# A change to a kernel

A Trainium2 kernel in Tile. Each change is traced through the code before it is run; then its result is given, and at the end why.

## The inputs

From the reference program:

~~~python
D_MODEL = 1024
BATCH = 1
SEQ = 1024
DEPTH = 1
D_MIX = 1024
GDN_HEADS = 4
GDN_HEAD_DIM = 128
GDN_WIDTH = 512
GDN_CONV = 4
GDN_CHUNK = 64
DSA_HEADS = 4
DSA_HEAD_DIM = 64
DSA_WIDTH = 256
DSA_Q_RANK = 256
DSA_KV_RANK = 128
IDX_HEADS = 4
IDX_DIM = 64
DSA_TOPK_MAX = 256
Q_BLOCK = 128
CONV_CH = 256
CONV_WIDTH = 31
MEM_LEN = 256
XA_HEADS = 4
XA_HEAD_DIM = 128
XA_WIDTH = 512
D_FF = 4 * D_MODEL
EPS = 1e-6
IN_SPLITS = (3 * GDN_WIDTH, GDN_WIDTH, GDN_HEADS, GDN_HEADS,
             DSA_Q_RANK, DSA_KV_RANK, IDX_DIM, IDX_HEADS, 2 * CONV_CH)
N_IN = 3 * GDN_WIDTH + GDN_WIDTH + 2 * GDN_HEADS + DSA_Q_RANK + DSA_KV_RANK + IDX_DIM + IDX_HEADS + 2 * CONV_CH
kernel_name = "hybrid_gdn_dsa_conformer_block"
~~~

The reference program's inputs, by name, type and shape:

~~~text
x: float32 [1, 1024, 1024]
mem: float32 [1, 256, 1024]
norm_mix: float32 [1, 1024]
w_in: float32 [1, 1024, 3020]
gdn_conv: float32 [1, 4, 1536]
gdn_a_log: float32 [1, 4]
gdn_dt_bias: float32 [1, 4]
gdn_norm: float32 [1, 128]
dsa_w_qb: float32 [1, 256, 256]
dsa_w_qi: float32 [1, 256, 256]
dsa_w_kvb: float32 [1, 128, 128]
dsa_q_norm: float32 [1, 64]
dsa_k_norm: float32 [1, 64]
conv_dw: float32 [1, 31, 256]
conv_dw_b: float32 [1, 256]
conv_ln_g: float32 [1, 256]
conv_ln_b: float32 [1, 256]
w_out: float32 [1, 1024, 1024]
norm_mem: float32 [1024]
norm_cross: float32 [1, 1024]
xa_wq: float32 [1, 1024, 512]
xa_wkv: float32 [1, 1024, 1024]
xa_q_norm: float32 [1, 128]
xa_k_norm: float32 [1, 128]
xa_wo: float32 [1, 512, 1024]
norm_mlp: float32 [1, 1024]
mlp_w1: float32 [1, 1024, 4096]
mlp_w2: float32 [1, 4096, 1024]
~~~

## The kernel

This version passes the check below. Parts that the changes do not touch are left out, as marked.

~~~python
from contextlib import ExitStack
import concourse.bass as bass
import concourse.tile as tile
from concourse import mybir
from concourse._compat import with_exitstack
from concourse.masks import make_identity
import concourse._compat as _compat
def _warn_once_fixed(msg, *args, **kwargs):
    kwargs.pop("level", None)
    pass
_compat.warn_once_per_call_stack = _warn_once_fixed
_compat.log.warn_once_per_call_stack = _warn_once_fixed
# ... lines 13 to 19 left out
BF = mybir.dt.bfloat16
I32 = mybir.dt.int32
# ... lines 22 to 24 left out
OP = mybir.AluOpType
# ... lines 26 to 28 left out
P = 128
T = 1024
D = 1024
NT = T // P
KT = D // P
H = 4
EPS = 1e-6
NEG = -1e30
W0 = 10
FF = 4096
GF = 1024
def sb_pool(tc, name, **kw):
    return tc.tile_pool(name=name, reuse_waits="tile", **kw)
class Block:
# ... lines 43 to 50 left out
    def setup(self):
        self.stage = ""
        tc, nc, ctx = self.tc, self.nc, self.ctx
        self.consts = ctx.enter_context(tc.tile_pool(name="consts", bufs=1))
        self.small = ctx.enter_context(tc.tile_pool(name="small", bufs=2))
# ... lines 56 to 62 left out
    def weave(self, *threads):
        live = [[0.0, i, r, g, self.stage] for i, (g, r) in enumerate(threads)]
        while live:
            e = min(live, key=lambda x: (x[0], x[1]))
            self.stage = e[4]
            c = next(e[3], None)
            e[4] = self.stage
            if c is None:
                live.remove(e)
            else:
                e[0] += c / e[2]
                yield c
    @staticmethod
    def seq(*gens):
        for g in gens:
            yield from g
    @staticmethod
    def some(gen, n, total=False):
        got = 0
        for c in gen:
            yield c
            got += c if total else 1
            if got >= n:
                return
    @staticmethod
    def drain(gen):
        for _ in gen:
            pass
    def psum(self, g):
        self.pss.close()
        self.ps = self.pss.enter_context(self.tc.tile_pool(name=f"ps{g}", bufs=1, space=PSUM, reuse_waits="tile"))
        self.gbanks = g
    def mm_ps(self, shape, name="mm"):
        own = self.gbanks and self.stage in ("gp", "gi", "gs", "gn", "xq", "xp")
        t = self.ps.tile([P, 512], F32, name=f"{self.stage}_{name}", tag="mg" if own else "mm",
                         bufs=self.gbanks if own else 8 - self.gbanks)
        n = 1
        for d in shape[1:]:
            n *= d
        t = t[:, :n]
        if len(shape) == 3:
            t = t.rearrange("p (a b) -> p a b", a=shape[1])
        if len(shape) == 4:
            t = t.rearrange("p (a b c) -> p a b c", a=shape[1], b=shape[2])
        return t
    def mm3(self, out, l, r, start, stop, on=False):
        mm = self.nc.tensor.matmul
        mm(out, l[0], r[0], start=start, stop=False, skip_group_check=on)
        mm(out, l[0], r[1], start=False, stop=False, skip_group_check=on)
        mm(out, l[1], r[0], start=False, stop=stop, skip_group_check=on)
# ... lines 113 to 116 left out
    def split(self, hi, lo, src):
        self.nc.scalar.copy(hi, src)
        self.nc.vector.tensor_sub(lo, src, hi.bitcast(F32))
    def rsqrt(self, ss, n, scale, eps, name, pool=None):
        V = self.nc.vector
# ... lines 122 to 125 left out
        V.tensor_scalar(x, ss, scale, eps, op0=OP.mult, op1=OP.add)
        V.tensor_scalar(i, x.bitcast(I32), 1, None, op0=OP.logical_shift_right)
# ... lines 128 to 132 left out
        V.scalar_tensor_tensor(y1, t, 2.38924456 * 0.703952253 * k, y, op0=OP.add, op1=OP.mult)
        V.tensor_mul(t, y1, y1)
        V.scalar_tensor_tensor(s, t, 1.0 / k ** 2, x, op0=OP.mult, op1=OP.mult)
        V.scalar_tensor_tensor(t, s, 10.0 / 3, s, op0=OP.subtract, op1=OP.mult)
        r = (pool or self.small).tile([P, n], F32, name=name + "_y")
        V.scalar_tensor_tensor(r, t, 5.0, y1, op0=OP.add, op1=OP.mult)
        return r
    def unit(self, pool, src, a, b, lo_eng=None, hi_act=False, raw_bufs=2, bufs=2, tag="w", cap=1024, rpool=None,
# ... lines 141 to 146 left out
        nc.sync.dma_start(raw[:, :n].rearrange("p (a b) -> p a b", a=a), src)
        if hi_act:
            nc.scalar.copy(hi[:, :n], raw[:, :n])
        else:
            nc.gpsimd.tensor_scalar(hi[:, :n], raw[:, :n], 1.0, 0.0, op0=OP.mult, op1=OP.add)
        (lo_eng or nc.gpsimd).tensor_sub(lo[:, :n], raw[:, :n], hi[:, :n].bitcast(F32))
        return (hi[:, :n].rearrange("p (a b) -> p a b", a=a), lo[:, :n].rearrange("p (a b) -> p a b", a=a))
    def rms_rows(self, pool, x, tag, bufs=2):
        y = pool.tile([P, D], F32, name=tag + "_y", bufs=bufs)
        ss = self.small.tile([P, 1], F32, name=tag + "_ss")
        self.nc.scalar.activation(y, x, AF.Square, accum_out=ss)
# ... lines 158 to 160 left out
    def rows_T(self, y, hi, lo):
        for g in range(2):
# ... lines 163 to 165 left out
            self.split(hi(g), lo(g), pt)
    def mem_norm(self, wu, mp, yp):
        self.stage = "mem"
        nc, A = self.nc, self.A
        ys = []
        for t in range(2):
            x = wu.tile([P, D], F32, name="wraw", bufs=2)
            nc.sync.dma_start(x, A["mem"][0, t * P:(t + 1) * P, :])
            y, r = self.rms_rows(yp, x, "mem")
            nc.scalar.activation(y, x, AF.Copy, scale=r)
# ... lines 176 to 182 stand in the diff
                k = g * 2 + i
                for t in range(2):
                    nc.tensor.transpose(pt[:, i, t], ys[t][:, k * P:(k + 1) * P], self.ident)
            for i in range(2):
                k = g * 2 + i
                src = pt[:, i].rearrange("p t c -> p (t c)")
                hi = self.mT[0][:, k]
                nc.scalar.activation(hi, src, AF.Copy, scale=self.gmc[:, k:k + 1])
                nc.vector.scalar_tensor_tensor(self.mT[1][:, k], src, self.gmc[:, k:k + 1], hi.bitcast(F32),
                                               op0=OP.mult, op1=OP.subtract)
            yield 0.9
    def mem_stage(self, wu, mp):
        nc, A, mT = self.nc, self.A, self.mT
# ... lines 196 to 198 left out
        gq = self.row_bc(mp, A["xa_q_norm"], P, "gq")
        gk = self.row_bc(mp, A["xa_k_norm"], P, "gk")
        gg = mp.tile([P, P], F32, name="gqk")
        nc.vector.scalar_tensor_tensor(gg, gq, 128.0 ** -0.5, gk, op0=OP.mult, op1=OP.mult)
        kn = {}
        def keys(g):
            pt = self.mm_ps([P, 2, 2, P])
            for h in range(2):
                for t in range(2):
                    nc.tensor.transpose(pt[:, h, t], kn[g][:, t, h], self.ident)
            kt = [mp.tile([P, 2, 256], F32R, name=f"kvt{i}") for i in range(2)]
            self.split(kt[0], kt[1], pt.rearrange("p h t c -> p h (t c)"))
            for i in range(2):
                nc.sync.dma_start(self.kT_d[i, :, 2 * g:2 * g + 2], kt[i].bitcast(F32))
        for g in range(4):
            self.stage = "mkv"
            ps = [self.mm_ps([P, 256]) for t in range(2)]
            for u in range(2):
                w = self.unit(wu, wkv[:, u * 4:u * 4 + 4, g * 256:(g + 1) * 256], 4, 256)
                for t in range(2):
                    for i in range(4):
                        k = u * 4 + i
                        sl = slice(t * P, (t + 1) * P)
                        self.mm3(ps[t], (mT[0][:, k, sl], mT[1][:, k, sl]), (w[0][:, i, :], w[1][:, i, :]),
# ... lines 223 to 240 stand in the diff
                for t in range(2):
                    self.split(vt[0][:, t], vt[1][:, t], ps[t])
                for i in range(2):
                    nc.sync.dma_start(self.v_d[i, :, :, (g - 2) * 256:(g - 1) * 256], vt[i].bitcast(F32))
            if g >= 2:
                keys(g - 2)
            yield 0.4
    def norm_small(self, np_, wu, hT, CQ, CK, ga, pw):
# ... lines 249 to 254 left out
        self.stage = "n1"
# ... lines 256 to 258 left out
        for u in range(4):
            w.append(self.unit(np_, wv[:, 2 * u:2 * u + 2, 2048:2508], 2, 460, bufs=4, tag="ws", cap=2 * 460,
                               rpool=wu, rtag="wraw", rcap=1024, hi_act=True, lo_eng=nc.vector if u % 2 == 0 else None))
            if u < 2:
                load(u + 1)
        pwk = self.prep_weights(pw, wu)
        for i in range(NT + 5):
            t = i
            if t < NT:
# ... lines 268 to 270 left out
                x = xs.pop(t)
# ... lines 272 to 274 left out
            if 0 <= t < NT:
                self.stage = "n1"
                sl = slice(t * P, (t + 1) * P)
                self.rows_T(ys.pop(t), *((lambda q, m=m: m[:, q * 4:q * 4 + 4, sl]) for m in hT))
            t = i - 2
            if 0 <= t < NT:
                self.stage = "small"
                sl = slice(t * P, (t + 1) * P)
                ps = self.mm_ps([P, 460])
                for k in range(KT):
                    self.mm3(ps, (hT[0][:, k, sl], hT[1][:, k, sl]),
                             (w[k // 2][0][:, k % 2, :], w[k // 2][1][:, k % 2, :]), k == 0, k == KT - 1)
# ... lines 287 to 292 left out
            if 0 <= t < NT:
                self.stage = "small"
                sl = slice(t * P, (t + 1) * P)
# ... lines 296 to 312 left out
    def gates(self, ga, pool):
        self.stage = "gate"
        nc, A, C = self.nc, self.A, self.consts
# ... lines 316 to 328 left out
        nc.gpsimd.affine_select(ut, ut, pattern=[[1, P]], compare_op=OP.is_ge, fill=0.0, base=0,
                                channel_multiplier=-1)
# ... lines 331 to 337 left out
        nc.scalar.activation(e, e, AF.Exp, scale=-1.0)
        nc.scalar.activation(e, e, AF.Ln, bias=1.0)
# ... lines 340 to 364 left out
    def prep_weights(self, pool, wu):
# ... lines 366 to 373 left out
        kv = pool.tile([P, NT, P], F32, name="pkv")
        ss = pool.tile([P, NT, 5], F32, name="pss")
        return wq, wkv, kv, ss
    def prep_tile(self, pool, pw, CQ, ck, t):
        nc = self.nc
        wq, wkv, kv, ss = pw
        sl = slice(t * P, (t + 1) * P)
        ps = self.mm_ps([P, 384])
# ... lines 382 to 394 left out
        pt = self.mm_ps([P, H, P])
# ... lines 396 to 401 left out
    def prep_keys(self, pool, pw):
        nc, A = self.nc, self.A
        kv, ss = pw[2:]
        gc = pool.tile([P, 2], F32, name="gqc")
        for j, nm in enumerate(("dsa_q_norm", "dsa_k_norm")):
            for s in range(2):
                src = A[nm]
                nc.sync.dma_start(gc[s * 64:(s + 1) * 64, j:j + 1],
                                  bass.AP(tensor=src.tensor, offset=src.offset, ap=[[1, 64], [1, 1]]))
        G = pool.tile([P, 1], F32, name="gqkc")
# ... lines 412 to 414 left out
        for n in range(2):
            ts = slice(n * 4, n * 4 + 4)
            VS = pool.tile([P, 4, P], F32R, name="QAp", bufs=2)
# ... lines 418 to 420 left out
            kn = pool.tile([P, 4, 2, 64], F32, name="qd", bufs=2)
# ... lines 422 to 426 left out
            KA = [pool.tile([P, 4, P], F32R, name="QAp", bufs=2) for _ in range(2)]
# ... lines 428 to 442 left out
    def idx_scores(self, pool, w, CQ, CK, SC, done):
        self.stage = "idx"
        nc = self.nc
        hi, lo = w
        for n in range(1, -1, -1):
            QS = []
            for h in range(H):
                sl = slice(n * 512, (n + 1) * 512)
                ps = self.mm_ps([P, 512])
                for k in range(2):
                    lh = [x[:, k, h].rearrange("p a b -> p (a b)") for x in (hi, lo)]
                    self.mm3(ps, lh, (CQ[0][:, k, sl], CQ[1][:, k, sl]), k == 0, k == 1)
                q = pool.tile([P, 512], F32R, name="QS", bufs=5)
                nc.scalar.copy(q, ps)
                nc.vector.tensor_sub(q[64:], ps[64:], q[64:].bitcast(F32))
                QS.append(q)
            yield 5.2
            for b in range(4 * n + 3, max(4 * n, 2) - 1, -1):
                K = (b + 1) * P
                q = slice((b - 4 * n) * P, (b - 4 * n + 1) * P)
                for g0 in range(0, K, 512):
                    w = min(512, K - g0)
                    for h in range(H):
                        ps = self.mm_ps([P, 512])
                        pv = ps[:, :w]
                        nc.tensor.matmul(pv, QS[h][:, q], CK[0][:, g0:g0 + w], start=True, stop=False)
                        nc.tensor.matmul(pv, QS[h][:, q], CK[1][:, g0:g0 + w], start=False, stop=True)
                        dst = SC[b][:, g0:g0 + w]
                        if h == 0:
                            nc.vector.tensor_scalar(dst, pv, 0.0, self.wsc[:, b, 0:1], op0=OP.max, op1=OP.mult)
                        else:
                            r = pool.tile([P, 512], F32, name="relu", bufs=2)
                            nc.scalar.activation(r[:, :w], pv, AF.Relu, scale=self.wab[:, b, h:h + 1])
                            nc.vector.scalar_tensor_tensor(dst, r[:, :w], self.wsg[:, b, h:h + 1], dst,
                                                           op0=OP.mult, op1=OP.add)
                d = SC[b][:, K - P:K]
                nc.gpsimd.affine_select(d, d, pattern=[[-1, P]], compare_op=OP.is_ge, fill=-3e38, base=0,
                                        channel_multiplier=1)
                self.stage = "topk"
                done(b)
                self.stage = "idx"
                yield K / 512 * 1.7
    def topk_key(self, pool, SC, HI, LO, b):
        V = self.nc.vector
        K = (b + 1) * P
        k32 = pool.tile([P, T], I32, name="k32", tag="kc", bufs=1)[:, :K]
        sb = SC[b].bitcast(I32)
        V.tensor_scalar(k32, sb, 31, 0x7FFFFFFF, op0=OP.arith_shift_right, op1=OP.bitwise_and)
        V.tensor_tensor(k32, k32, sb, op=OP.bitwise_xor)
        V.tensor_copy(HI[b], k32.bitcast(I16)[:, 1::2])
        self.nc.scalar.copy(LO[b], k32.bitcast(U16)[:, 0::2])
    def topk(self, pool, SC, HI, LO, NEGM):
# ... lines 495 to 578 stand in the diff
    def proj(self, w, hT, n):
        sl = slice(n * 512, (n + 1) * 512)
        ps = self.mm_ps([P, 512])
        for k in range(KT):
            self.mm3(ps, [x[:, k] for x in w], (hT[0][:, k, sl], hT[1][:, k, sl]), k == 0, k == KT - 1)
        return ps
    def z_gate(self, wu, wp, hT):
        self.stage = "z"
        nc = self.nc
        self.gz_d = self.dram.tile([NT, P, H, P], F32, name="gz_d")
        for h in range(H):
            w = self.unit128(wu, 1536 + h * P)
            for n in range(2):
# ... lines 592 to 594 left out
                nc.gpsimd.tensor_scalar(z, z, self.gnc, 0.0, op0=OP.mult, op1=OP.add)
# ... lines 596 to 598 left out
    def taps(self, pool):
        self.stage = "taps"
        nc, A, C = self.nc, self.A, self.consts
        rows = pool.tile([121, P], F32, name="taprows")
        nc.sync.dma_start(rows[0:48, :], A["gdn_conv"][0].rearrange("j (i p) -> (j i) p", p=P))
        nc.sync.dma_start(rows[48:110, :], A["conv_dw"][0].rearrange("j (i p) -> (j i) p", p=P))
        nc.sync.dma_start(rows[110:112, :], A["conv_dw_b"].rearrange("o (i p) -> (o i) p", p=P))
        nc.sync.dma_start(rows[112:113, :], A["gdn_norm"])
        nc.sync.dma_start(rows[113:121, :], A["norm_mem"].rearrange("(i p) -> i p", p=P))
        pt = self.mm_ps([P, 121])
        nc.tensor.transpose(pt, rows, self.ident[0:121, 0:121])
# ... lines 610 to 617 stand in the diff
    def ug_stage(self, wu, wp, hT, Y):
        self.stage = "ug"
        nc = self.nc
        for c in range(2):
            th = []
            for o in (2764, 2508):
                w = self.unit128(wu, o + c * P)
                for n in range(2):
                    ps = self.proj(w, hT, n)
                    if o == 2764:
# ... lines 628 to 635 stand in the diff
        nc = self.nc
        self.qkv_d = self.dram.tile([NT, P, 12, P], F32, name="qkv_d")
        for i in range(12):
            w = self.unit128(wu, i * P)
            xb = wp.tile([P, T + 3], F32, name="xb", bufs=2)
            nc.gpsimd.memset(xb[:, 0:3], 0.0)
            for n in range(2):
                ps = self.proj(w, hT, n)
                nc.scalar.copy(xb[:, 3 + n * 512:3 + (n + 1) * 512], ps)
                yield 5.2
            acc = wp.tile([P, T], F32, name="acc", bufs=2)
            tmp = wp.tile([P, T], F32, name="xtap", bufs=1)
            for d, x, j in ((acc, xb[:, 3:], 3), (tmp, xb[:, 0:T], 0)):
                nc.scalar.activation(d, x, AF.Copy, scale=self.cw[:, j, i:i + 1])
            nc.gpsimd.tensor_add(acc, acc, tmp)
            for d in range(1, 3):
                nc.vector.scalar_tensor_tensor(acc, xb[:, 3 - d:3 - d + T], self.cw[:, 3 - d, i:i + 1], acc,
                                               op0=OP.mult, op1=OP.add)
# ... lines 654 to 656 left out
    def gdn_norms(self, pool):
        self.stage = "gn"
        nc, C = self.nc, self.consts
        V = nc.vector
        ss = C.tile([P, NT, 2 * H], F32, name="qkss")
        for n in range(NT):
            x = pool.tile([P, 2 * H, P], F32, name="gnx", bufs=2)
            nc.sync.dma_start(x, self.qkv_d[n, :, 0:2 * H, :])
            for i in range(2):
                pt = self.mm_ps([P, H, P])
                for h in range(H):
                    nc.tensor.transpose(pt[:, h], x[:, i * H + h], self.ident)
                for h in range(H):
                    nc.scalar.activation(pt[:, h], pt[:, h], AF.Square, accum_out=ss[:, n, i * H + h:i * H + h + 1])
            yield 0.9
        r = self.rsqrt(ss.rearrange("p n i -> p (n i)"), 64, 1.0, EPS, "rg", C).rearrange("p (n i) -> p n i", i=2 * H)
        self.rk = r[:, :, H:]
        self.gk, self.nb, self.f = (C.tile([P, NT, H], F32, name=x) for x in ("gk", "nb", "of"))
        V.tensor_mul(self.gk, self.rk, self.nbeta)
        V.tensor_mul(self.nb, self.rk, self.nbexp)
# ... lines 677 to 700 stand in the diff
            self.nc.vector.tensor_scalar(r, r, 0.5, None, op0=OP.mult)
            self.cln.append(r)
    def conv_norm(self, pool, thp):
        self.stage = "cv"
        nc = self.nc
        V, G = nc.vector, nc.gpsimd
        acc, (lg, lb) = self.cacc, self.cln
        pts = []
        mv = self.small.tile([P, NT, 2], F32, name="cmv")
        for t in range(NT):
            if t % 2 == 0:
                pts.append(self.mm_ps([P, 2, 256]))
            pt = pts[-1][:, t % 2]
            for c in range(2):
                nc.tensor.transpose(pt[:, c * P:(c + 1) * P], acc[c][:, t * P:(t + 1) * P], self.ident)
            st = self.small.tile([P, 6], F32, name="cst")
            V.bn_stats(st, pt)
            V.bn_aggr(mv[:, t], st)
            if t % 4 == 3:
# ... lines 720 to 726 stand in the diff
            V.tensor_mul(yc, yc, lg[:, None, :].to_broadcast([P, 4, 256]))
            G.tensor_add(yc, yc, lb[:, None, :].to_broadcast([P, 4, 256]))
            th = thp.tile([P, 4, 256], F32, name="cth", tag="mem_y", bufs=2)
            nc.scalar.activation(th, yc, AF.Tanh)
            V.scalar_tensor_tensor(yc, th, 1.0, yc, op0=OP.add, op1=OP.mult)
            nc.sync.dma_start(self.yc_d[n * 4:n * 4 + 4].rearrange("t p c -> p t c"), yc)
            if "yc" in self.dumps:
                nc.sync.dma_start(self.dumps["yc"][:, n * 4:n * 4 + 4, :], yc)
            yield 1.0
    def gdn_consts(self, pool):
# ... lines 737 to 740 left out
        for k in range(4, 7):
            w = 2 ** k
            m = pool.tile([P, P], I32, name=f"mask{k}")
# ... lines 744 to 747 left out
            nc.gpsimd.affine_select(mv, ov, pattern=[[-2 * w, nbk], [0, w]], compare_op=OP.is_ge, fill=0.0,
                                    base=-w, channel_multiplier=1)
            nc.gpsimd.affine_select(mv, mv, pattern=[[2 * w, nbk], [0, w]], compare_op=OP.is_ge, fill=0.0,
                                    base=2 * w - 1, channel_multiplier=-1)
            self.masks[k] = m
        self.Z = {}
        for k in range(4, 7):
            z = pool.tile([P, H, P], F32, name=f"Z{k}")
            nc.gpsimd.tensor_copy(z, self.ident[:, None, :].to_broadcast([P, H, P]))
            self.Z[k] = z
    def block_mask(self, pool):
# ... lines 759 to 761 left out
        nc.gpsimd.affine_select(bm, bm, pattern=[[-16, 8], [0, 16]], compare_op=OP.is_ge, fill=0.0, base=0,
                                channel_multiplier=1)
        nc.gpsimd.affine_select(bm, bm, pattern=[[16, 8], [0, 16]], compare_op=OP.is_ge, fill=0.0, base=15,
                                channel_multiplier=-1)
# ... lines 766 to 769 left out
    def col(t4):
        return t4.rearrange("p (h o) -> p h o", o=1).to_broadcast([P, H, P])
    def blk_view(self, d, n):
        return d[n].rearrange("(h b) j i -> (b j) h i", h=H)
    def gdn_pre(self, pool, n, c):
        self.stage = "gp"
        nc = self.nc
        mm = nc.tensor.matmul
        V, G, Sc = nc.vector, nc.gpsimd, nc.scalar
# ... lines 779 to 796 left out
        Sc.activation(E, E, AF.Exp, scale=-1.0)
# ... lines 798 to 801 left out
        pa = self.mm_ps([P, H, P])
# ... lines 803 to 823 left out
        G.affine_select(Em, E, pattern=[[0, H], [1, P]], compare_op=OP.is_ge, fill=0.0, base=0, channel_multiplier=-1)
# ... lines 825 to 838 left out
    def gdn_blocks(self, pool, n):
        self.stage = "gb"
        nc = self.nc
        V = nc.vector
        N = H * 8
        A, W = (pool.tile([N, 272], F32, name=x, bufs=1) for x in ("Ab", "Wb"))
# ... lines 845 to 847 left out
        def diag(x, w):
# ... lines 849 to 872 left out
    def gdn_post(self, pool, n, c):
        self.stage = "gi"
        nc = self.nc
        mm = nc.tensor.matmul
        V, G, Sc = nc.vector, nc.gpsimd, nc.scalar
# ... lines 878 to 888 left out
        X = tl("X", 2)
        Sc.copy(X, px)
        yield 0.45
        for k in range(4, 7):
# ... lines 893 to 898 left out
            if k < 6:
# ... lines 900 to 902 left out
                X = tl("X", 2)
# ... lines 904 to 916 left out
    def gdn_scan(self, pool, n, c):
        self.stage = "gs"
        nc, col = self.nc, self.col
        mm = nc.tensor.matmul
        V, G, Sc = nc.vector, nc.gpsimd, nc.scalar
# ... lines 922 to 965 left out
    def dsa_scores(self, pool, pmp, b, hp, KA, NEGM, Pm):
        self.stage = "da"
        nc = self.nc
        V, Sc = nc.vector, nc.scalar
        K = (b + 1) * P
# ... lines 971 to 995 left out
    def dsa_values(self, pool, b, hp, Pm, VS):
        self.stage = "da"
        nc = self.nc
        V, Sc = nc.vector, nc.scalar
# ... lines 1000 to 1006 left out
        for j0 in js0 + [None] * LAG:
# ... lines 1008 to 1049 left out
    def big_w(self, *args):
        w = []
        self.drain(self.big_w_steps(w, *args))
# ... lines 1053 to 1065 left out
    def out_a(self, pool, t, w):
        self.stage = "wa"
        nc, A = self.nc, self.A
        sl = slice(t * P, (t + 1) * P)
        yT = [pool.tile([P, 4, P], F32R, name=f"yTa{i}", bufs=1) for i in range(2)]
        yc = pool.tile([P, 256], F32, name="yci", bufs=1)
# ... lines 1072 to 1074 left out
        pt = self.mm_ps([P, 2, P])
# ... lines 1076 to 1099 left out
        self.stage = "wb"
        nc = self.nc
        yT = [pool.tile([P, H, P], F32R, name=f"yT{i}", bufs=2) for i in range(2)]
        pt = self.mm_ps([P, H, P])
# ... lines 1104 to 1112 left out
        self.stage = "wb"
# ... lines 1114 to 1129 left out
        self.stage = "xq"
# ... lines 1131 to 1134 left out
        self.stage = "xq"
        nc = self.nc
        ps = self.mm_ps([P, H, P])
# ... lines 1138 to 1147 left out
        self.stage = "xq"
        pt = self.mm_ps([P, H, P])
# ... lines 1150 to 1155 left out
        self.stage = "xp"
# ... lines 1157 to 1178 left out
        self.stage = "xv"
# ... lines 1180 to 1192 left out
        self.stage = "xv"
# ... lines 1194 to 1199 left out
    def cross_w(self, x, y, t, oT, wo, g3):
        self.stage = "xw"
        nc = self.nc
        sl = slice(t % 2 * P, (t % 2 + 1) * P)
# ... lines 1204 to 1215 left out
        nc.scalar.activation(y, x, AF.Square, accum_out=ss)
# ... lines 1217 to 1219 left out
        self.stage = "n3"
# ... lines 1221 to 1266 left out
    def mlp(self, pool, blk, h3, wq):
        self.stage = "mlp"
        nc, A = self.nc, self.A
        V, G, Sc = nc.vector, nc.gpsimd, nc.scalar
# ... lines 1271 to 1279 left out
        def half(x, pool=blk2, tag="blk2"):
# ... lines 1281 to 1297 left out
        def new(name, tag=None):
            return lambda: early.pop(name, None) or pool.tile(bshape, F32, name=name, tag=tag or name)
        early = {"wsum": pool.tile(bshape, F32, name="wsum", tag="wsum")}
        NG = FF // GF
        for g in range(NG):
            q = dict(zip(("11", "12", "21", "22"), [raw(x) for x in self.w1_blocks(g)] if g else wq + [raw(x) for x in self.w1_blocks(0)[2:]]))
            left = self.block_sums(V if g else G, q, {"new": new("wsum")}, False)
            right = self.block_sums(V, h3, {"new": new("hsum", "asum")}, False)
# ... lines 1306 to 1341 left out
            right = self.block_sums(V, q, {"new": new("wsum")}, False)
            ps = {}
            for p in (1, 5, 6, 3, 7, 2, 4):
                l, r, ch, dst = self.PRODS[p]
                l, r = act(left(l)), half(right(r))
                for tt in range(4):
# ... lines 1348 to 1353 left out
                    for c in dst:
# ... lines 1355 to 1357 left out
                        if g == NG - 1 and p in (3, 7, 2, 4):
                            nc.sync.dma_start(self.out[0, t * P:(t + 1) * P, m * 512:(m + 1) * 512], x)
    def run(self):
# ... lines 1361 to 1370 left out
        ngs, hps, gas, wus, ts = (ExitStack() for _ in range(5))
        ngp = ngs.enter_context(sb_pool(tc, "ngp", bufs=1))
        NEGM = {b: ngp.tile([P, (b + 1) * P], BF, name=f"negm{b}") for b in range(NT)}
        HI = {b: NEGM[b].bitcast(I16) for b in blocks}
        wu = wus.enter_context(sb_pool(tc, "wu", bufs=1, side="right"))
        hp = hps.enter_context(sb_pool(tc, "hp", bufs=1))
        hT = [hp.tile([P, KT, T], F32R, name=f"hT{i}") for i in range(2)]
        with sb_pool(tc, "ctp", bufs=1) as ctp:
            CQ = [ctp.tile([P, 2, T], F32R, name=f"CQ{i}") for i in range(2)]
            CK = [ctp.tile([P, T], F32R, name=f"CK{i}") for i in range(2)]
            with sb_pool(tc, "prep", bufs=1, side="right") as pp:
                with sb_pool(tc, "n1", bufs=1, side="right") as np_:
                    pw = self.norm_small(np_, wu, hT, CQ, CK, ga, pp)
                ixs = ExitStack()
                ip = ixs.enter_context(sb_pool(tc, "idxp", bufs=1))
                ug = self.ug_stage(wu, ip, hT, lambda: Y)
                wi = self.idx_weights(ip, wu)
                self.taps(pp)
                self.drain(self.some(ug, 2))
                self.gates(ga, pp)
                self.prep_keys(pp, pw)
            self.dump("hT0", hT[0].bitcast(F32))
            self.dump("hT1", hT[1].bitcast(F32))
            for b in range(2):
                nc.gpsimd.memset(NEGM[b], 0.0)
                d = NEGM[b][:, b * P:]
                nc.gpsimd.affine_select(d, d, pattern=[[-1, P]], compare_op=OP.is_ge, fill=NEG, base=0,
# ... lines 1398 to 1434 stand in the diff
        gpa = gas.enter_context(sb_pool(tc, "gdna", bufs=1))
        gpc = gas.enter_context(sb_pool(tc, "gdnc", bufs=1))
        self.block_mask(gpa)
        self.gdn_consts(gpc)
        pre = [self.gdn_pre(gpa, 0, c[0]), self.weave((self.gdn_pre(gpa, 1, c[1]), 1.0), (self.gdn_blocks(gpa, 0), 1.0)),
               self.gdn_post(gpc, 0, c[0])]
        pre = self.seq(*pre)
        self.drain(self.weave((pre, 1.0), (self.mem_stage(wu, mkp), 2.6), (topk, 0.7), (self.conv_norm(cva, myp), 0.7)))
        for b in range(NT):
            self.dump(f"NEGM{b}", NEGM[b])
        ts.close()
        wus.close()
        with ExitStack() as bs:
            pmp = bs.enter_context(sb_pool(tc, "pm", bufs=1, side="right"))
            wap = bs.enter_context(sb_pool(tc, "woa", bufs=1, side="right"))
            gpb = bs.enter_context(sb_pool(tc, "gdnb", bufs=1, side="right"))
            dp = bs.enter_context(sb_pool(tc, "dsa", bufs=1))
            self.psum(4)
            self.S = None
            KA = [dp.tile([P, T], F32R, name=f"KA{i}") for i in range(2)]
            VS = dp.tile([P, NT, P], F32R, name="VS")
# ... lines 1456 to 1462 left out
            fill = self.dsa_out(dp, pmp, wap, KA, VS, NEGM, wa, fw)
            for n in range(NT + 1):
                ths = []
                if n > 0:
                    ths.append((self.gdn_scan(gpb, n - 1, c[n - 1]), 6.0))
                if 0 < n < NT:
                    ths.append((self.gdn_post(gpc, n, c[n]), 8.0))
                if n + 1 < NT:
                    ths.append((self.gdn_blocks(gpa, n + 1), 4.0))
                if n + 2 < NT:
                    ths.append((self.gdn_pre(gpa, n + 2, c[n + 2]), 5.0))
                ths.append((self.some(fill, 11.0, True), 11.0))
                self.drain(self.weave(*ths))
                if n > 0:
                    c[n - 1].clear()
            self.drain(fill)
        gas.close()
        ngs.close()
        with ExitStack() as bs:
# ... lines 1482 to 1494 left out
            with sb_pool(tc, "xl", bufs=1, side="right") as xl, sb_pool(tc, "xe", bufs=1, side="right") as xe, \
# ... lines 1496 to 1504 left out
                def cross_w(t):
# ... lines 1506 to 1508 left out
                    else:
                        if t == 6:
                            y67.append(blk.tile([P, 2, D], F32, name="n3y2", tag="blk"))
# ... lines 1512 to 1520 left out
                self.drain(self.some(ws, 3))
                with tc.issue_after(self.row_load.ins):
                    self.drain(ws)
                    self.drain(self.big_w_steps(wq, slot, lambda: blk.tile([P, 1024], F32, name="wraw", tag="blk"),
# ... lines 1525 to 1531 left out
                for i in range(NT + 6):
# ... lines 1533 to 1562 left out
                    if 0 <= pr < 4:
                        self.drain(g)
# ... lines 1565 to 1576 left out
            with sb_pool(tc, "mlp", bufs=1, side="right") as mp:
# ... lines 1578 to 1581 left out
                self.drain(mlp)
# ... lines 1583 to 1589 left out
def kernel(**inputs):
# ... lines 1591 to 1595 left out
    for name in _INS:
        a = _np.ascontiguousarray(inputs[name])
        arrays[f"in_{name}"] = a
        A[name] = nc.dram_tensor(f"in_{name}", a.shape, mybir.dt.from_np(a.dtype), kind="ExternalInput").ap()
# ... lines 1600 to 1604 left out
~~~

## The check

Each version is built for the chip and then run in the instruction-level simulator with its race detector on. The run must end, and the outputs must be finite and agree with the reference within bounds. A version can fail by a data race, a semaphore race, a deadlock, NaN or inf, wrong values, a read of memory that it has not written, or a refusal by the build. The simulator fills memory that was never written with NaN and refuses most reads of bytes that still belong to an earlier tile. Tile gives a tile its slot at its first write; tiles of one tag take their slots in the order in which the code first writes them, while other ready work may be reordered; a deadlock over slots is found when the kernel is built.

## Change 1, to the kernel above

~~~diff
--- before.py
+++ after.py
@@ -176,7 +176,7 @@
             ys.append(y)
             yield 0.1
         self.stage = "mem"
-        self.mT = [mp().tile([P, KT, 256], F32R, name=f"mT{i}") for i in range(2)]
+        self.mT = [mp.tile([P, KT, 256], F32R, name=f"mT{i}", tag=f"Y{i}") for i in range(2)]
         for g in range(4):
             pt = self.mm_ps([P, 2, 2, P])
             for i in range(2):
@@ -223,18 +223,16 @@
                                  k == 0, k == KT - 1)
                 yield 2.6
             if g < 2:
-                kv = mp.tile([P, 2, 2, P], F32, name="kv")
                 kss = self.small.tile([P, 4], F32, name="kss")
                 kn[g] = mp.tile([P, 2, 2, P], F32, name="kn")
                 for t in range(2):
                     src = ps[t].rearrange("p (h d) -> p h d", h=2)
-                    nc.scalar.copy(kv[:, t], src)
                     nc.scalar.activation(kn[g][:, t], src, AF.Square)
                 nc.vector.reduce_sum(kss, kn[g].rearrange("p t h d -> p (t h) d"), axis=AX.X)
                 kr = self.rsqrt(kss, 4, 1.0 / 128, EPS, "rkm")
                 for t in range(2):
                     for h in range(2):
-                        nc.vector.scalar_tensor_tensor(kn[g][:, t, h], kv[:, t, h], kr[:, t * 2 + h:t * 2 + h + 1],
+                        nc.vector.scalar_tensor_tensor(kn[g][:, t, h], ps[t][:, h * P:(h + 1) * P], kr[:, t * 2 + h:t * 2 + h + 1],
                                                        gg, op0=OP.mult, op1=OP.mult)
             else:
                 vt = [mp.tile([P, 2, 256], F32R, name=f"kvt{i}") for i in range(2)]
@@ -495,84 +493,76 @@
         self.stage = "topk"
         nc = self.nc
         V, Sc = nc.vector, nc.scalar
-        groups = [(5, 6, 7), (2, 3, 4)]
+        acts, dves = (2, 3, 4, 5), (6, 7)
+        order = acts + dves
+        N = len(order)
         junk = pool.tile([P, T], I16, name="junk")
-        junka = pool.tile([P, (groups[1][-1] + 1) * P], BF, name="junka")
-        def state(name, g):
-            return pool.tile([P, 4], F32, name=f"{name}{g}")[:, :len(groups[g])]
-        st = []
-        for g, grp in enumerate(groups):
-            d = {n: state("tk_" + n, g) for n in ("cnt", "t", "cand", "cm", "thr", "thr2", "t16", "need")}
-            V.memset(d["cand"], 0.5 if g else -0.5)
-            for j, b in enumerate(grp):
+        junka = pool.tile([P, (acts[-1] + 1) * P], BF, name="junka")
+        cnt, t, cand, cm, thr, thr2, t16, need, nsg, neq, r = (
+            pool.tile([P, N], F32, name="tk_" + n)
+            for n in ("cnt", "t", "cand", "cm", "thr", "thr2", "t16", "need", "nsg", "neq", "r"))
+        V.memset(cand, -0.5)
+        for j, b in enumerate(order):
+            K = (b + 1) * P
+            V.memset(thr[:, j:j + 1], K - (512 if b in acts else 256) + 0.5)
+            V.memset(thr2[:, j:j + 1], 2 * K - (512 if b in acts else 256) + 0.5)
+        def count(X):
+            for j, b in enumerate(order):
                 K = (b + 1) * P
-                V.memset(d["thr"][:, j:j + 1], 511.0 - K if g else 255.5)
-                V.memset(d["thr2"][:, j:j + 1], 511.0 - 2 * K if g else 255.5)
-            st.append(d)
-        def count(g, X):
-            d = st[g]
-            for j, b in enumerate(groups[g]):
-                K = (b + 1) * P
-                c, n = d["cand"][:, j:j + 1], d["cnt"][:, j:j + 1]
-                if g:
-                    Sc.activation(junka[:, :K], X[b], AF.Sign, bias=c, accum_out=n)
+                c, n = cand[:, j:j + 1], cnt[:, j:j + 1]
+                if b in acts:
+                    Sc.activation(junka[:, :K], X[b], AF.Sign, bias=c, scale=-1.0, accum_out=n)
                 else:
-                    V.tensor_scalar(junk[:, :K].bitcast(X[b].dtype), X[b], c, None, op0=OP.is_ge, op1=OP.add, accum_out=n)
-        def search(X, thr):
+                    V.tensor_scalar(junk[:, :K].bitcast(X[b].dtype), X[b], c, None, op0=OP.is_lt, op1=OP.add, accum_out=n)
+        def search(X, th):
             for s in range(15, -1, -1):
-                for g in (1, 0):
-                    d = st[g]
-                    sign = -1.0 if g else 1.0
-                    half = float(2 ** (s - 1)) if s else 1.0
-                    count(g, X)
-                    V.tensor_scalar(d["cm"], d["cand"], -half * sign, None, op0=OP.add)
-                    V.tensor_tensor(d["t"], d["cnt"], d[thr], op=OP.is_ge)
-                    V.scalar_tensor_tensor(d["cand"], d["t"], sign * 2 ** s, d["cm"], op0=OP.mult, op1=OP.add)
+                count(X)
+                V.tensor_scalar(cm, cand, -float(2 ** (s - 1) if s else 1), None, op0=OP.add)
+                V.tensor_tensor(t, cnt, th, op=OP.is_le)
+                V.scalar_tensor_tensor(cand, t, float(2 ** s), cm, op0=OP.mult, op1=OP.add)
                 yield 1.0
-        yield from search(HI, "thr")
-        for g in (1, 0):
-            d = st[g]
-            V.tensor_scalar(d["t16"], d["cand"], -1.0 if g else 1.0, 0.5, op0=OP.mult, op1=OP.add)
-            V.tensor_scalar(d["cand"], d["cand"], -1.0 if g else 1.0, None, op0=OP.add)
-            count(g, HI)
-            V.tensor_sub(d["need"], d["thr2"], d["cnt"])
-            for j, b in enumerate(groups[g]):
-                V.scalar_tensor_tensor(LO[b], HI[b], d["t16"][:, j:j + 1], LO[b], op0=OP.is_equal, op1=OP.mult)
-            V.memset(d["cand"], -32767.5 if g else 32767.5)
+        yield from search(HI, thr)
+        V.tensor_scalar(t16, cand, 0.5, None, op0=OP.add)
+        V.tensor_scalar(cand, cand, 1.0, None, op0=OP.add)
+        count(HI)
+        V.tensor_sub(need, thr2, cnt)
+        for j, b in enumerate(order):
+            V.scalar_tensor_tensor(LO[b], HI[b], t16[:, j:j + 1], LO[b], op0=OP.is_equal, op1=OP.mult)
+        V.memset(cand, 32767.5)
+        yield 1.0
+        yield from search(LO, need)
+        V.tensor_scalar(cand, cand, 0.5, None, op0=OP.add)
+        ih, il = (pool.tile([P, N], I32, name=x) for x in ("ih", "il"))
+        V.tensor_copy(ih, t16)
+        V.tensor_copy(il, cand)
+        V.tensor_scalar(ih, ih, 16, None, op0=OP.logical_shift_left)
+        V.tensor_tensor(ih, ih, il, op=OP.bitwise_or)
+        V.tensor_scalar(il, ih, 31, 0x7FFFFFFF, op0=OP.arith_shift_right, op1=OP.bitwise_and)
+        V.tensor_tensor(ih, ih, il, op=OP.bitwise_xor)
+        TH = ih.bitcast(F32)
+        EQ = NEGM
+        for j, b in enumerate(order):
+            K = (b + 1) * P
+            V.tensor_scalar(EQ[b], SC[b], TH[:, j:j + 1], None, op0=OP.is_equal, op1=OP.add, accum_out=neq[:, j:j + 1])
+            if b in acts:
+                Sc.activation(junka[:, :K], SC[b], AF.Sign, bias=TH[:, j:j + 1], scale=-1.0, accum_out=nsg[:, j:j + 1])
+            else:
+                V.tensor_scalar(junk[:, :K].bitcast(BF), SC[b], TH[:, j:j + 1], None, op0=OP.is_gt, op1=OP.add,
+                                accum_out=nsg[:, j:j + 1])
+        na = len(acts)
+        V.tensor_add(r[:, :na], nsg[:, :na], neq[:, :na])
+        for j, b in enumerate(acts):
+            V.memset(thr[:, j:j + 1], 256.0 - (b + 1) * 64)
+        V.scalar_tensor_tensor(r[:, :na], r[:, :na], 0.5, thr[:, :na], op0=OP.mult, op1=OP.add)
+        V.tensor_scalar(r[:, na:], nsg[:, na:], -1.0, 256.0, op0=OP.mult, op1=OP.add)
+        for j, b in enumerate(order):
+            K = (b + 1) * P
+            cs = pool.tile([P, T], F32, name="cs", tag="kc", bufs=1)[:, :K]
+            V.tensor_tensor_scan(cs, EQ[b], EQ[b], 0.0, op0=OP.add, op1=OP.bypass)
+            V.scalar_tensor_tensor(cs, cs, r[:, j:j + 1], EQ[b], op0=OP.is_gt, op1=OP.mult)
+            V.scalar_tensor_tensor(cs, SC[b], TH[:, j:j + 1], cs, op0=OP.is_lt, op1=OP.add)
+            nc.gpsimd.tensor_scalar(NEGM[b], cs, NEG, 0.0, op0=OP.mult, op1=OP.add)
             yield 1.0
-        yield from search(LO, "need")
-        for g in (1, 0):
-            d = st[g]
-            V.tensor_scalar(d["cand"], d["cand"], -1.0 if g else 1.0, 0.5, op0=OP.mult, op1=OP.add)
-        for g, grp in enumerate(groups):
-            d = st[g]
-            ih = pool.tile([P, 4], I32, name=f"ih{g}")[:, :len(grp)]
-            il = pool.tile([P, 4], I32, name=f"il{g}")[:, :len(grp)]
-            V.tensor_copy(ih, d["t16"])
-            V.tensor_copy(il, d["cand"])
-            V.tensor_scalar(ih, ih, 16, None, op0=OP.logical_shift_left)
-            V.tensor_tensor(ih, ih, il, op=OP.bitwise_or)
-            V.tensor_scalar(il, ih, 31, 0x7FFFFFFF, op0=OP.arith_shift_right, op1=OP.bitwise_and)
-            V.tensor_tensor(ih, ih, il, op=OP.bitwise_xor)
-            TH = ih.bitcast(F32)
-            nge, neq, r = state("nge", g), state("neq", g), state("tkr", g)
-            EQ = {}
-            for j, b in enumerate(grp):
-                K = (b + 1) * P
-                EQ[b] = NEGM[b]
-                V.tensor_scalar(junk[:, :K].bitcast(BF), SC[b], TH[:, j:j + 1], None, op0=OP.is_ge, op1=OP.add,
-                                accum_out=nge[:, j:j + 1])
-                V.tensor_scalar(EQ[b], SC[b], TH[:, j:j + 1], None, op0=OP.is_equal, op1=OP.add,
-                                accum_out=neq[:, j:j + 1])
-            V.scalar_tensor_tensor(r, neq, 256.0, nge, op0=OP.add, op1=OP.subtract)
-            for j, b in enumerate(grp):
-                K = (b + 1) * P
-                cs = pool.tile([P, T], F32, name="cs", tag="kc", bufs=1)[:, :K]
-                V.tensor_tensor_scan(cs, EQ[b], EQ[b], 0.0, op0=OP.add, op1=OP.bypass)
-                V.scalar_tensor_tensor(cs, cs, r[:, j:j + 1], EQ[b], op0=OP.is_gt, op1=OP.mult)
-                V.scalar_tensor_tensor(cs, SC[b], TH[:, j:j + 1], cs, op0=OP.is_lt, op1=OP.add)
-                nc.gpsimd.tensor_scalar(NEGM[b], cs, NEG, 0.0, op0=OP.mult, op1=OP.add)
-                yield 1.0
     def unit128(self, wp, c0):
         wv = self.A["w_in"][0].rearrange("(k p) n -> p k n", p=P)
         return self.unit(wp, wv[:, :, c0:c0 + P], KT, P)
@@ -610,8 +600,7 @@
         tp = C.tile([P, 121], F32, name="taps")
         nc.vector.tensor_copy(tp, pt)
         self.cw = tp[:, 0:48].rearrange("p (j i) -> p j i", i=12)
-        self.dw = C.tile([P, 31, 2], F32, name="dw")
-        nc.vector.tensor_scalar(self.dw.rearrange("p j i -> p (j i)"), tp[:, 48:110], 0.5, None, op0=OP.mult)
+        self.dwt = tp[:, 48:110]
         self.dwb = tp[:, 110:112]
         self.gnc = tp[:, 112:113]
         self.gmc = tp[:, 113:121]
@@ -628,8 +617,9 @@
                         th.append(wp.tile([P, 512], F32, name="th", bufs=2))
                         nc.scalar.activation(th[-1], ps, AF.Tanh, scale=0.5)
                     else:
-                        nc.vector.scalar_tensor_tensor(Y()[:, c, 30 + n * 512:30 + (n + 1) * 512], th.pop(0), 1.0, ps,
-                                                       op0=OP.add, op1=OP.mult)
+                        y = th.pop(0)
+                        nc.vector.scalar_tensor_tensor(y, y, 1.0, ps, op0=OP.add, op1=OP.mult)
+                        self.split(*(x[:, c, 30 + n * 512:30 + (n + 1) * 512] for x in Y()), y)
                     yield 5.2
     def qkv_stage(self, wu, wp, hT):
         self.stage = "qkv"
@@ -677,24 +667,34 @@
         V.tensor_mul(self.kf, self.rk, self.kf)
         V.tensor_scalar(self.f, r[:, :, 0:H], 128.0 ** -0.5, None, op0=OP.mult)
         yield 0.1
-    def conv_taps(self, pools, Y, c):
-        nc = self.nc
-        NG = 16
-        pa, pt = pools
-        a = pa.tile([P, T], F32, name=f"cacc{c}")
+    def conv_taps(self, pool, Y, c):
+        nc = self.nc
+        NP, ND = 31, 4
+        self.stage = "cv"
+        ps = [self.mm_ps([P, 512]) for _ in range(2)]
+        for j0 in range(0, NP, ND):
+            dg = pool.tile([P, 2, ND, P], F32R, name="diag", bufs=2)
+            m = min(ND, NP - j0)
+            for i, w in enumerate((self.dwh, self.dwl)):
+                d = dg[:, i, :m]
+                nc.gpsimd.affine_select(d, w[:, j0:j0 + m, c:c + 1].bitcast(F32).to_broadcast([P, m, P]),
+                                        pattern=[[0, m], [-1, P]], compare_op=OP.is_equal, fill=0.0, base=0,
+                                        channel_multiplier=1)
+            for j in range(j0, min(j0 + ND, NP)):
+                self.stage = "cv"
+                for n in range(2):
+                    sl = slice(j + n * 512, j + (n + 1) * 512)
+                    self.mm3(ps[n], [dg[:, i, j - j0] for i in range(2)], [y[:, c, sl] for y in Y], j == 0, j == NP - 1)
+                yield 1.4
+        a = pool.tile([P, T], F32, name=f"cacc{c}")
         self.cacc.append(a)
-        nc.scalar.activation(a, Y[:, c, 0:T], AF.Identity, scale=self.dw[:, 0, c:c + 1], bias=self.dwb[:, c:c + 1])
-        for j in range(1, NG):
-            self.stage = "cv"
-            t = pt.tile([P, T], F32, name="ctmp", bufs=2)
-            nc.scalar.activation(t, Y[:, c, j:j + T], AF.Copy, scale=self.dw[:, j, c:c + 1])
-            nc.gpsimd.tensor_add(a, a, t)
-            yield 1.0
-        for j in range(NG, 31):
-            self.stage = "cv"
-            nc.vector.scalar_tensor_tensor(a, Y[:, c, j:j + T], self.dw[:, j, c:c + 1], a, op0=OP.mult, op1=OP.add)
-            yield 1.0
+        for n in range(2):
+            nc.scalar.activation(a[:, n * 512:(n + 1) * 512], ps[n], AF.Identity, bias=self.dwb[:, c:c + 1])
+        yield 0.2
     def conv_gain(self, pool):
+        dw, self.dwh, self.dwl = (pool.tile([P, 31, 2], d, name=n) for n, d in (("dw", F32), ("dwh", F32R), ("dwl", F32R)))
+        self.nc.vector.tensor_scalar(dw.rearrange("p j i -> p (j i)"), self.dwt, 0.5, None, op0=OP.mult)
+        self.split(self.dwh, self.dwl, dw)
         self.cln = []
         for nm in ("conv_ln_g", "conv_ln_b"):
             r = self.row_bc(pool, self.A[nm], 256, nm)
@@ -720,7 +720,7 @@
                 yield 1.0
         r = self.rsqrt(mv[:, :, 1], NT, 1.0, EPS, "rln")
         for n in range(2):
-            yc = pool.tile([P, 4, 256], F32, name="cyc", tag="ctmp", bufs=2)
+            yc = pool.tile([P, 4, 256], F32, name="cyc", tag="diag", bufs=2)
             for i in range(4):
                 t = n * 4 + i
                 V.tensor_scalar(yc[:, i], pts[t // 2][:, t % 2], mv[:, t, 0:1], r[:, t:t + 1], op0=OP.subtract, op1=OP.mult)
@@ -1398,37 +1398,34 @@
                                         channel_multiplier=1)
             tkp = ts.enter_context(sb_pool(tc, "tkp", bufs=1, side="right"))
             yp = ts.enter_context(sb_pool(tc, "yp", bufs=1, side="right"))
-            Y = yp.tile([P, 2, T + 30], F32, name="Y")
-            for i in range(2):
-                nc.gpsimd.memset(Y[:, i, 0:30], 0.0)
+            Y = [yp.tile([P, 2, T + 30], F32R, name=f"Y{i}") for i in range(2)]
+            for y in Y:
+                nc.gpsimd.memset(y[:, :, 0:30].bitcast(F32), 0.0)
             LO = {b: tkp.tile([P, (b + 1) * P], U16, name=f"lo{b}") for b in blocks}
             SC = {b: tkp.tile([P, (b + 1) * P], F32, name=f"SC{b}") for b in blocks}
             topk = self.topk(tkp, SC, HI, LO, NEGM)
             self.drain(self.some(ug, 2))
-            cva = ts.enter_context(sb_pool(tc, "cva", bufs=1, side="right"))
-            self.cacc = []
-            conv = self.conv_taps((cva, cva), Y, 0)
             self.drain(self.weave(
-                (self.idx_scores(ip, wi, CQ, CK, SC, lambda b: self.topk_key(tkp, SC, HI, LO, b)), 2.0), (ug, 1.0), (self.some(conv, 14), 1.0)))
+                (self.idx_scores(ip, wi, CQ, CK, SC, lambda b: self.topk_key(tkp, SC, HI, LO, b)), 2.0), (ug, 1.0)))
             ixs.close()
             for b in blocks:
                 self.dump(f"SC{b}", SC[b])
         c = [{} for _ in range(NT)]
         zp = hps.enter_context(sb_pool(tc, "zp", bufs=1))
-        cvp = ts.enter_context(sb_pool(tc, "cvp", bufs=1, side="right"))
-        self.conv_gain(cvp)
-        conv = self.seq(conv, self.conv_taps((cvp, cva), Y, 1))
+        cva = ts.enter_context(sb_pool(tc, "cva", bufs=1, side="right"))
+        self.cacc = []
+        self.conv_gain(cva)
+        conv = self.seq(*(self.conv_taps(cva, Y, i) for i in range(2)))
         z = self.z_gate(wu, zp, hT)
         myp = ts.enter_context(sb_pool(tc, "myp", bufs=1, side="right"))
-        mem = self.mem_norm(wu, lambda: mtp, myp)
+        mem = self.mem_norm(wu, yp, myp)
         with sb_pool(tc, "wp", bufs=1, side="right") as wp:
             qkv = self.qkv_stage(wu, wp, hT)
-            self.drain(self.weave((self.seq(self.some(qkv, 18), self.some(mem, 2), qkv), 5.2), (self.some(topk, 25), 1.0),
-                                  (self.some(conv, 44), 0.75)))
-        mtp = ts.enter_context(sb_pool(tc, "mtp", bufs=1, side="right"))
+            self.drain(self.weave((self.seq(self.some(qkv, 18), self.some(mem, 2), qkv), 5.2), (self.some(topk, 28), 1.15),
+                                  (self.some(conv, 54), 3.0)))
         with sb_pool(tc, "gnp", bufs=1, side="right") as gnp:
-            self.drain(self.weave((self.seq(self.some(z, 2), mem, self.some(z, 1), self.weave((z, 5.2), (self.gdn_norms(gnp), 2.0))), 5.2),
-                                  (self.some(topk, 8), 1.0), (conv, 0.75)))
+            self.drain(self.weave((self.seq(self.some(z, 3), mem, self.weave((z, 5.2), (self.gdn_norms(gnp), 2.0))), 5.2),
+                                  (self.some(topk, 7), 1.0), (conv, 5.0)))
         self.psum(3)
         mkp = ts.enter_context(sb_pool(tc, "mkp", bufs=1, side="right"))
         hps.close()
~~~

### Trace

1. Inventory of the hunks.
 - `mem_norm`: `mT` now comes from `yp` under tags `Y0`, `Y1`.
 - `mem_stage`: `kv` is gone and the key scaling reads PSUM `ps[t]`.
 - `topk`: two state sets become one `[P, 6]` set; counts become "less than", `acts` on ScalarE and `dves` on VectorE.
 - `taps`: `dw` becomes the view `dwt`.
 - `ug_stage`: computes in `th` and splits into `Y[0]`, `Y[1]`.
 - `conv_taps`: diagonal matmuls, two PSUM banks per channel, tag `diag`.
 - `conv_gain`: makes `dw`, `dwh`, `dwl`. `conv_norm`: `cyc` takes tag `diag`.
 - `run`: `Y` pair, one `cva`, no `cvp` or `mtp`, new yield counts.

2. Convolution indices. `Y` is 1054 columns wide. At j=0, n=0 the slice is 0:512; at j=15, n=1 it is 527:1039; at j=30, n=1 it is 542:1054, the exact end. Columns 0:30 are written by `nc.gpsimd.memset(y[:, :, 0:30].bitcast(F32), 0.0)` and the rest by the split in `ug_stage` for c = 0, 1 and n = 0, 1. All are written before a read.

3. Diagonals. `pattern=[[0, m], [-1, P]]` with `channel_multiplier=1` gives p - i, kept where zero. So `dg[p, i, jj, p]` is the tap and all else is 0. Groups start at 0, 4, ..., 28; the last has m = 3 and j - j0 reaches 2, so the unwritten fourth block is not read. The operands are SBUF on GpSimd, which is legal. Input values come from `self.split(self.dwh, self.dwl, dw)` in `conv_gain(cva)`, called before any conv step runs. `dw` and `self.dwt` are both `[P, 62]` in (j i) order.

4. PSUM flags. `j == 0` starts and `j == NP - 1` stops each of `ps[0]`, `ps[1]`. Could the second start clear the first group's bits? The Trainium skill's PSUM page limits the clear to the output's own 2 KiB bank, and each `mm_ps` is a full `[P, 512]` F32 tile, one bank. The groups stay apart. The output adds bias `dwb` once; the gate still gives twice the sigmoid product and the taps are still halved, so the scale matches the removed code.

5. Could two banks held over a long conv starve the others? Once it holds its banks, conv needs only `Y`, the taps, two `diag` slots and its `cacc` tile; nothing it then waits on comes from `qkv`, `z` or `mem`. Its banks therefore free in the end. It finishes before `self.psum(3)`, since `(conv, 5.0)` is drained there.

6. `mT` in the slots of `Y`. Sizes are 8*256*4 = 8192 bytes against 2*1054*4 = 8432, so it fits. Does conv still read `Y` once `mT` is wanted? One channel yields 31 + 1 = 32, two yield 64; 54 are used in the first drain, leaving 9 at 1.4 and one at 0.2. At rate 5.0 these end at 2.56. The other thread takes three `z` yields first; their cost is in unprinted lines. If each is 5.2, `mem` resumes at 3.0, after conv. Even with later conv reads, those reads need no `mT`: channel 1 already holds its banks, and four `mem` banks plus two leave two. No cycle appears, and Tile's release waits on every accessor of `Y`.

7. `ug_stage`. `y = th.pop(0)`; the in-place `scalar_tensor_tensor` takes one PSUM input, `ps`. `self.split` then receives hi, lo, src in that order. `Y()` returns the list by the time it is called: the first two yields are tanh only, two more follow before the weave, and `Y` is bound before the third. `th` has two slots, freed after each split.

8. `topk` arithmetic. For `acts`, Sign(c - x) summed is K - 2·ge, and ge ≥ 256 means ≤ K - 512; `thr` adds 0.5. For `dves`, K - ge ≤ K - 256. The final `cand` is T - 0.5, so `t16` is T and `cand + 1` counts above T. Then `thr2 - cnt` is K - 512 + 2·gt + 0.5 for `acts` and K - 256 + gt + 0.5 for `dves`; both are the right low-half bounds. Starting at 32767.5 spans 0 to 65535.

9. Tie budget. For `acts`, `nsg + neq` = lt - gt + eq = K - 2·gt; half of it plus 256 - 64(b+1) gives 256 - gt. For `dves`, 256 - gt directly. Ties contribute 0 under Sign, and TH minus the fill -3e38 stays finite. `EQ = NEGM` overwrites bytes of `HI`, but the last `HI` read is the `LO[b]` masking, which precedes it and is tracked. `thr` is rewritten only after its search. `junka` holds 768 columns, K for b = 5. Yields are 16 + 1 + 16 + 6 = 39; 28 + 7 leaves four for the last weave.

10. `mem_stage`. The new operation reads `ps[t][:, h * P:(h + 1) * P]` in PSUM, with `kr` and `gg` in SBUF: one PSUM tensor input, legal. The banks are held longer. With one `kn` slot, g=1's Square waits for `keys(0)`; g=1's two banks, g=2's two and the transpose bank make five, exactly 8 - 3. `conv_norm`'s four `pts` depend on `cacc` alone and free again. The removed copy took no other consumer with it, and Square already held the same banks across that wait.

11. Space. In the `wp` phase the old figure is 8432 + 12288 + 14336 = 35056 bytes; the new is 16864 + 8192 + 8192 + 2048 + about 768 = 36064. `consts` and `tkp` give back roughly 400, so growth is about 600 bytes. The full total needs unprinted tiles. Later phases lose `mtp` (16384) and `kv` (2048). `cyc` and `diag` are both 4096 bytes with bufs 2.

12. Weighing. No certain fault is met. The riskiest new access is `mT` over `Y`; `self.seq(self.some(z, 3), mem, ...)` beside `(conv, 5.0)` places it after the conv reads if `z` costs are as supposed, and the slot release covers it otherwise. The remaining doubts are the small space growth and the build's acceptance of a bitcast memset feeding F32R matmuls. The forecast is a pass.

Verdict before the run: it passes the check (chance of passing: 77 in 100).

### Result

The version passed the check. It also gave the right result on a Trainium2 chip.

## Why change 1 passed

A near version was refused by the build:

~~~text
ValueError: Not enough space for pool "mkp" with 9.5 kb per partition, max_allocated=0 in MemoryType.SB. There was 8.21875 kb per partition left
  Pool allocated at kernel.py:1433
  line 1602, in kernel: tile_hybrid_block(tc, A, out)
~~~

From that version to this one:

~~~diff
--- before.py
+++ after.py
@@ -177,5 +177,5 @@
             yield 0.1
         self.stage = "mem"
-        self.mT = [mp().tile([P, KT, 256], F32R, name=f"mT{i}") for i in range(2)]
+        self.mT = [mp.tile([P, KT, 256], F32R, name=f"mT{i}", tag=f"Y{i}") for i in range(2)]
         for g in range(4):
             pt = self.mm_ps([P, 2, 2, P])
@@ -224,10 +224,8 @@
                 yield 2.6
             if g < 2:
-                kv = mp.tile([P, 2, 2, P], F32, name="kv")
                 kss = self.small.tile([P, 4], F32, name="kss")
                 kn[g] = mp.tile([P, 2, 2, P], F32, name="kn")
                 for t in range(2):
                     src = ps[t].rearrange("p (h d) -> p h d", h=2)
-                    nc.scalar.copy(kv[:, t], src)
                     nc.scalar.activation(kn[g][:, t], src, AF.Square)
                 nc.vector.reduce_sum(kss, kn[g].rearrange("p t h d -> p (t h) d"), axis=AX.X)
@@ -235,5 +233,5 @@
                 for t in range(2):
                     for h in range(2):
-                        nc.vector.scalar_tensor_tensor(kn[g][:, t, h], kv[:, t, h], kr[:, t * 2 + h:t * 2 + h + 1],
+                        nc.vector.scalar_tensor_tensor(kn[g][:, t, h], ps[t][:, h * P:(h + 1) * P], kr[:, t * 2 + h:t * 2 + h + 1],
                                                        gg, op0=OP.mult, op1=OP.mult)
             else:
@@ -1421,13 +1419,12 @@
         z = self.z_gate(wu, zp, hT)
         myp = ts.enter_context(sb_pool(tc, "myp", bufs=1, side="right"))
-        mem = self.mem_norm(wu, lambda: mtp, myp)
+        mem = self.mem_norm(wu, yp, myp)
         with sb_pool(tc, "wp", bufs=1, side="right") as wp:
             qkv = self.qkv_stage(wu, wp, hT)
             self.drain(self.weave((self.seq(self.some(qkv, 18), self.some(mem, 2), qkv), 5.2), (self.some(topk, 28), 1.15),
-                                  (self.some(conv, 40), 2.3)))
-        mtp = ts.enter_context(sb_pool(tc, "mtp", bufs=1, side="right"))
+                                  (self.some(conv, 54), 3.0)))
         with sb_pool(tc, "gnp", bufs=1, side="right") as gnp:
-            self.drain(self.weave((self.seq(self.some(z, 2), mem, self.some(z, 1), self.weave((z, 5.2), (self.gdn_norms(gnp), 2.0))), 5.2),
-                                  (self.some(topk, 7), 1.0), (conv, 3.0)))
+            self.drain(self.weave((self.seq(self.some(z, 3), mem, self.weave((z, 5.2), (self.gdn_norms(gnp), 2.0))), 5.2),
+                                  (self.some(topk, 7), 1.0), (conv, 5.0)))
         self.psum(3)
         mkp = ts.enter_context(sb_pool(tc, "mkp", bufs=1, side="right"))
~~~

Space at `mkp` is where it could most easily have broken. The near version's build refused it: 9.5 kb asked, 8.21875 kb left.

The printed tiles give that request: `gq`, `gk`, `gg` at 512 bytes each, `kv` and `kn` at 2048 each, two `kvt` at 2048 each, in all 9728 bytes, which is 9.5 kb.

Two edits cure it. Without `kv`, read instead as `ps[t][:, h * P:(h + 1) * P]`, the request is 7680 bytes, 7.5 kb, which already fits in 8.21875 kb. `tag=f"Y{i}"` puts each 8192-byte `mT` into an 8432-byte slot of `yp`, so the `mtp` pool, 16384 bytes and still open at `mkp`, disappears. Either edit alone would close the deficit by this count (not run).

The rule, that live pools must fit together, comes from the message. The price of sharing is that `mT` must follow the last reads of `Y`. `(self.some(conv, 54), 3.0)` leaves ten short conv yields, `(conv, 5.0)` speeds them, and `self.some(z, 3)` delays `mem`. The PSUM read is legal: the Trainium skill allows a VectorE instruction one PSUM tensor input.

The trace in hindsight. Step 11 is false in its growth figure, and it stopped short of the deciding sum: it counted `mtp` (16384) and `kv` (2048) as gone, but totalled the `wp` phase and did not sum `mkp`, whose printed tiles give 7680 bytes. Its 36064 recounts, but the old figure it is set against does not. The old `self.conv_taps((cvp, cva), Y, 1)` drew `ctmp` from `cva`, so `cvp` held `cacc1` (4096) and two rows of 1024, which is 6144 bytes and not 14336. The extra 8192 is either `ctmp` counted twice or `myp`, which the new figure leaves out. Like for like the old figure is 26864, so the `wp` phase grew by 9200 bytes less the roughly 400 given back, not by about 600, and step 12's "small space growth" repeats the error.

Step 10 left one point short: "depend on `cacc` alone". The four `pts` also take `mm` slots in code order. With rate 0.7, the second pair comes at about 1.43, before g=1 takes its banks at about 2.15, so the five banks suffice.

Step 6 supposed the `z` costs, and its "leave two" assumes eight banks under an unprinted `gbanks`. The pass settles step 12's doubts about space and the bitcast memset.

To carry over. When a change doubles one long-lived buffer, sum the tiles of each pool opened later while it lives. If a later tile takes over the old tile's tag, check whether it enlarges the slot, and that no last read of the old tile waits on the new tile or on work behind it.
